# A change to a kernel

A Trainium2 kernel in raw Bass. Each change is traced through the code before it is run; then its result is given, and at the end why.

## The inputs

From the reference program:

~~~python
D_MODEL = 1024
BATCH = 1
SEQ = 512
DEPTH = 1
D_RWKV = D_MODEL
RWKV_HEAD = 64
RWKV_HEADS = D_RWKV // RWKV_HEAD
LORA_W = 64
LORA_A = 64
LORA_G = 128
DECAY_SCALE = math.exp(-0.5)
GN_EPS = 64e-5
D_CONV = D_MODEL
CONV_WIDTH = 31
N_EXPERTS = 64
TOP_K = 8
N_GROUPS = 8
TOPK_GROUPS = 4
D_EXPERT = 256
D_SHARED = 256
ROUTED_SCALE = 2.5
MOE_BLOCK = 1024
N_BRANCH = 2
LN_EPS = 1e-5
RW_SPLITS = (D_RWKV, D_RWKV, D_RWKV, LORA_W, LORA_W, LORA_A, LORA_A, LORA_G)
RW_COLS = sum(RW_SPLITS)
P_TOTAL = RW_COLS + 2 * D_CONV + N_BRANCH * D_MODEL
kernel_name = "hybrid_rwkv7_conformer_moe_encoder"
_drawn_inputs = setup_inputs
def setup_inputs(seed: int = 0) -> dict:
    key = jax.random.key(seed)
    ks = iter(jax.random.split(key, 48))
    L, D, E, F, Fs = DEPTH, D_MODEL, N_EXPERTS, D_EXPERT, D_SHARED
    beta = (8.0 * DEPTH) ** -0.25
    nrm = lambda shape, s: jax.random.normal(next(ks), shape, jnp.float32) * s
    uni = lambda shape, lo, hi: jax.random.uniform(next(ks), shape, jnp.float32, lo, hi)
    gain = lambda shape: 1.0 + nrm(shape, 0.05)
    return {
        "x": nrm((BATCH, SEQ, D), 1.0),
        "c": nrm((BATCH, D), 1.0),
        "ada_w": nrm((L, D, 6 * D), 0.5 * D ** -0.5),
        "ada_b": nrm((L, 6 * D), 0.02),
        "w_in": nrm((L, D, P_TOTAL), D ** -0.5),
        "shift_mu": uni((L, 2, RW_COLS), 0.0, 0.5),
        "w0": uni((L, 2, D_RWKV), -5.0, 1.0),
        "w_up": nrm((L, 2, LORA_W, D_RWKV), 0.1),
        "a0": nrm((L, 2, D_RWKV), 0.2),
        "a_up": nrm((L, 2, LORA_A, D_RWKV), 0.5 * LORA_A ** -0.5),
        "g_up": nrm((L, LORA_G, D_RWKV), LORA_G ** -0.5),
        "k_k": 0.85 + nrm((L, D_RWKV), 0.05),
        "k_a": gain((L, D_RWKV)),
        "r_k": nrm((L, RWKV_HEADS, RWKV_HEAD), 0.1),
        "lnx_w": gain((L, D_RWKV)),
        "lnx_b": nrm((L, D_RWKV), 0.02),
        "conv_w": nrm((L, CONV_WIDTH, D_CONV), CONV_WIDTH ** -0.5),
        "conv_b": nrm((L, D_CONV), 0.02),
        "cnorm_w": gain((L, D_CONV)),
        "cnorm_b": nrm((L, D_CONV), 0.02),
        "cpw_w": nrm((L, D_CONV, D), beta * D_CONV ** -0.5),
        "cpw_b": nrm((L, D), 0.02),
        "gate_b": nrm((L, N_BRANCH, D), 0.1),
        "w_o": nrm((L, D, D), beta * D ** -0.5),
        "ln1_w": gain((L, D)),
        "ln1_b": nrm((L, D), 0.02),
        "router_w": nrm((L, D, E), D ** -0.5),
        "router_b": nrm((L, E), 0.01),
        "exp_gate": nrm((L, E, D, F), D ** -0.5),
        "exp_up": nrm((L, E, D, F), D ** -0.5),
        "exp_down": nrm((L, E, F, D), beta * F ** -0.5),
        "sh_gate": nrm((L, D, Fs), D ** -0.5),
        "sh_up": nrm((L, D, Fs), D ** -0.5),
        "sh_down": nrm((L, Fs, D), beta * Fs ** -0.5),
        "ln2_w": gain((L, D)),
        "ln2_b": nrm((L, D), 0.02),
    }
def setup_inputs(seed=0):
    import zlib
    import numpy as np
    out = dict(_drawn_inputs(seed))
    spreads = {}
    factors = {'lnx_b': 2.804, 'conv_b': 2.867, 'cnorm_b': 3.016, 'ln2_b': 2.943, 'cnorm_w': 2.823}
    for name, (base, spread) in spreads.items():
        noise = np.random.default_rng([zlib.crc32(name.encode()), seed]).standard_normal(out[name].shape)
        drawn = base * np.exp(spread * noise) if base else spread * noise
        out[name] = __import__('jax').numpy.asarray(drawn.astype(out[name].dtype))
    for name, factor in factors.items():
        out[name] = (out[name] * factor).astype(out[name].dtype)
    return out
~~~

## The kernel

This version passes the check below. Parts that the changes do not touch are left out, as marked.

~~~python
from contextlib import ExitStack
import math
import concourse.bass as bass
from concourse import mybir
F32 = mybir.dt.float32
I32 = mybir.dt.int32
F32R = mybir.dt.float32r
ALU = mybir.AluOpType
ACT = mybir.ActivationFunctionType
AX_X = mybir.AxisListType.X
P = 128
T = 512
D = 1024
# ... lines 14 to 22 left out
def hold(pool, sem, value, held):
    pool.wait_ge(sem, value)
    pool.sem_inc(held, 1)
# ... lines 26 to 36 left out
    def wait(self, but=0):
# ... lines 38 to 65 left out
    def keep(ap, base, pattern, mult, op=ALU.is_ge):
# ... lines 67 to 108 left out
def modulation_and_norm(nc, g, x, c, ada_w, ada_b, shift_mu, conv_w, conv_b, cnorm_w, cnorm_b, cpw_b, gate_b,
                        w0, a0, k_k, k_a, r_k, lnx_w, lnx_b, w_in):
    with ExitStack() as ctx:
# ... lines 112 to 240 left out
        def _(v):
# ... lines 242 to 246 left out
            v.sem_inc(rows_read, 1)
# ... lines 248 to 257 left out
            v.sem_inc(rows_read, 1)
# ... lines 259 to 320 left out
def tap_plan():
    work = {"ha": 0.7, "r": 1.7, "k": 1.7, "v": 1.7, "lora": 1.7}
    quota, ends, credit, done = [], [], 0.0, 0
    for n in range(N_U):
        credit += 5.45 + (4.0 if n in MOD_AFTER else 0.0) - 1.3 - (work.get(TILES[n - 1][0], 0.0) if n else 2.5)
        there = 2 * CW * (n // 4)
        q = max(0, min(int(credit / 0.67), there - done, KC * CW - done))
        credit = min(credit - 0.67 * q, 4.0)
        quota.append(q)
        done += q
        while len(ends) < KC // 2 and done >= 2 * CW * (len(ends) + 1):
            ends.append(n)
    assert done == KC * CW
    return quota, ends
def projections_and_conv(nc, g, ada_w, ada_b, w_in, cpw_w, w_up, a_up):
    with ExitStack() as ctx:
# ... lines 337 to 368 left out
        names = """w_high w_low tile_done base_done padded taps conv_done mean_done cent sq_done var_done std_done
            lora_in inb_in wst_in lo_tanh kk_done kk_sq ss_done root_done kk_floor kk_rn zw th logw scanned edone
            exps gauss pchain achain keyed rs_done nrm silu h_high h_split mod_done part_done part_read u_split mrow_done mod_out brow_in""".split()
        S = {n: s.sem(n) for n in names}
# ... lines 373 to 436 left out
        def _(pool):
# ... lines 438 to 440 left out
            def decay_and_rate(d):
                pool.wait_ge(S["th"], 2 * d + 2)
                ch(nc.gpsimd.tensor_scalar(tw[d], tw[d], -DS / 2, -DS / 2, ALU.mult, ALU.add))
                pool.sem_inc(S["logw"], 1)
# ... lines 445 to 451 left out
                nc.gpsimd.tensor_tensor(tw[d], Ls[d], tw[d], ALU.subtract).then_inc(S["edone"], 1)
# ... lines 453 to 544 left out
        def _(act):
# ... lines 546 to 601 left out
            def exps(d):
                act.wait_ge(S["edone"], d + 1)
# ... lines 604 to 643 left out
        def _(v):
# ... lines 645 to 696 left out
            def scan(d):
                v.wait_ge(S["logw"], d + 1)
                r = slice(None) if d == 0 else slice(None, None, -1)
                nc.vector.tensor_tensor_scan(Ls[d][:, r], g["cmask"][:], tw[d][:, r], 0.0, ALU.mult, ALU.add).then_inc(S["scanned"], 1)
# ... lines 701 to 711 left out
            for n in range(N + 1):
# ... lines 713 to 730 left out
                    normal()
                if n == E_CONV + 6:
                    v.wait_ge(S["root_done"], 1)
                    ch(nc.vector.tensor_scalar(nrm, nrm, 1e-12, None, ALU.max))
                    nc.vector.reciprocal(nrm, nrm).then_inc(S["kk_rn"], 1)
                if n == E_CONV + 11:
                    scan(0)
                if n == E_CONV + 13:
                    scan(1)
def constants(nc, g):
    with ExitStack() as ctx:
        s = Scope(nc, ctx, "const")
        ms, done = s.sem("ms"), s.sem("done")
        block = ctx.enter_context(nc.Block())
        @block.gpsimd
        def _(pool):
            nc.gpsimd.memset(g["ident"][:], 0.0).then_inc(ms, 1)
            nc.gpsimd.memset(g["cz"][:], 0.0).then_inc(done, 1)
            nc.gpsimd.memset(g["sel"][:, 0:7], 0.0).then_inc(done, 1)
            nc.gpsimd.memset(g["sel"][:, 7:8], 1.0).then_inc(done, 1)
            nc.gpsimd.memset(g["sel"][:, 8:15], 0.0).then_inc(done, 1)
            nc.gpsimd.memset(g["mean1024"][:], 1.0 / D).then_inc(done, 1)
            nc.gpsimd.memset(g["eps"][:, 0:1], LN_EPS).then_inc(done, 1)
            nc.gpsimd.memset(g["eps"][:, 1:2], 64e-5).then_inc(done, 1)
            pool.wait_ge(ms, 1)
            nc.gpsimd.affine_select(out=g["ident"][:], in_=g["ident"][:], compare_op=ALU.not_equal, fill=1.0, base=0,
                                    pattern=[[-1, P]], channel_multiplier=1).then_inc(done, 1)
NCH = T // C
PAIRS = D // P
JOBS = 2 * PAIRS
DS = math.exp(-0.5)
GN_EPS = 64e-5
HALF_C = C // 2
QUAD = NCH // 2
UNITS = 2
QS = 4
RAS = 3
BL = 16
NB = C // BL
HEADS = [slice(h * HD, (h + 1) * HD) for h in range(2)]
CORNER = BL * C + BL
PLANE = 2 * NB * CORNER
IMAGE = NCH * PLANE
FILL = {0: {"A": (("TQ", 0),), "B": (("Z", 1), ("TV", 0), ("Z", 2)), "C": (("Z", 3), ("MV", 0), ("GB", 2)), "D": (("Z", 4), ("TB", 0)),
            "E": (("Z", 5), ("TK", 0), ("GB", 3), ("ZW", 4)), "F": (("Z", 6), ("GK", 1), ("Z", 7)), "G": (("SS", 2),), "H": (("G", 0),),
            "I": ()},
        1: {"A": (("TQ", 0),), "B": (("Z", 1), ("MEAN", -1), ("Z", 2)), "C": (("Z", 3), ("MV", 0), ("KN", 2)), "D": (("Z", 4), ("TB", 0)),
# ... lines 778 to 784 stand in the diff
            n, k, end = J - 1, k, JOBS
        elif name in BY_PAIR:
            n, k, end = J // 2 + k, 0, PAIRS
        else:
            n, k, end = J + k, 0, JOBS
        if 0 <= n < end:
            yield name, n, k
def order(d):
    return list(range(NCH)) if d == 0 else list(range(NCH - 1, -1, -1))
class UnitUses:
    def __init__(self):
        self.use, self.of, self.taken = {}, {}, 0
        self.take(FIRST)
        for J in range(JOBS):
            for at in "ABCDE":
                self.take(fills(J, at))
            self.take([("AC", J, 0)])
            self.take(fills(J, "F"))
            self.take([("PR", J, 0)])
            for at in "GHI":
                self.take(fills(J, at))
        self.take([("MEAN", PAIRS - 1, 0), ("VAR", PAIRS - 1, 0), ("DV", PAIRS - 1, 0)])
    def take(self, keys):
        for key in keys:
            if key[0] != "Z":
                self.use[key] = (self.taken % UNITS, self.taken // UNITS)
                self.of[self.use[key]] = key
                self.taken += 1
def rwkv(nc, g, w_up, a_up, g_up):
    plan = UnitUses()
    uses = plan.use
    with ExitStack() as ctx:
        s = Scope(nc, ctx, "rwkv")
        inb = [g["inb0"]] + [s.sb(f"inb{i}", [P, 3, T]) for i in range(1, 3)]
        lo = g["lo"]
        wst = [g["wst0"], s.sb("wst1", [P, 2, P])]
        gst = s.sb("gst", [P, P])
        par, lnx = g["par"], g["lnx"]
        kk = [g["kk0"], s.sb("kk1", [P, T])]
        sq, sq2 = g["sq"], s.sb("sq2", [P, T])
        nrm, rn, dev, rd = (s.sb(n, [P, QUAD, 2]) for n in ("nrm", "rn", "dev", "rd"))
        tw, ta, lw, Ls, Es = (s.sb(n, [P, T]) for n in ("tw", "ta", "lw", "Ls", "Es"))
        eE, eN, eL = (s.sb(n, [P, T]) for n in ("eE", "eN", "eL"))
        kd = g["kd"]
        bb = s.sb("bb", [P, T])
        bon = [s.sb(f"bon{i}", [P, T]) for i in range(3)]
        gbuf = [s.sb(f"gbuf{i}", [P, T]) for i in range(2)]
# ... lines 832 to 845 left out
        W, AC, RP = (s.sb(n, [P, NCH, 2, C]) for n in ("W", "AC", "RP"))
        Sb = s.sb("Sb", [P, 2, C])
        yf, fsq, yn = (s.sb(n, [P, T]) for n in ("yf", "fsq", "yn"))
        fin = [s.sb(f"fin{i}", [P, 2, T]) for i in range(2)]
        mlow, mup, mg, side, eye, sum64, mean64, cmask = (g[n] for n in MASKS)
        unit = [s.ps(f"unit{i}", (P, 2, 512)) for i in range(UNITS)]
        sbank, ybank, tbank, xbank = (s.ps(n) for n in ("sbank", "ybank", "tbank", "xbank"))
        X = xbank[:, 0:BL * BL].rearrange("p (i j) -> p i j", i=BL)
        full = [s.sem(f"full{i}") for i in range(UNITS)]
        free = [s.sem(f"free{i}") for i in range(UNITS)]
        names = """gst_ready kk_sq th logw scanned edone kk_done exps
            bd_ready masks unit_mat zeroed cleared ra_read rat_ready dumped0 dumped1 blocks solved stored landed0 landed1 start_ready u_full u_read t_full tn_ready tt_ready t5a t5d ac_dve
            s_full s_ready ys_done y_full y_read rkk bon_done gm_done cent squared rn_ready rd_ready merged
            vchain pchain achain""".split()
        S = {n: s.sem(n) for n in names}
        in_ready = [s.sem(f"in_ready{i}") for i in range(3)]
        wst_ready, fin_ready = ([s.sem(f"{n}{i}") for i in range(2)] for n in ("wst_ready", "fin_ready"))
        block = ctx.enter_context(nc.Block())
        def rep(ap, n):
            a = ap.unsqueeze(1)
            return a.broadcast_to([P, n] + list(ap.shape[1:]))
        def flat(ap):
            return ap.rearrange("p a t -> p (a t)")
        def wait_full(eng, key):
            u, n = uses[key]
            eng.wait_ge(full[u], n + 1)
            return unit[u]
        def wait_read(eng, key):
            u, n = uses[key]
            eng.wait_ge(free[u], n + 1)
        def now_read(ins, key):
            ins.then_inc(free[uses[key][0]], 1)
        def rows_of(image, d, c):
            return bass.AP(image.tensor, d * IMAGE + c * NB * CORNER, [[C, HD], [PLANE, NCH], [1, C]])
        def corners_of(image, first, n):
            return bass.AP(image.tensor, first * CORNER, [[CORNER, n], [C, BL], [1, BL]])
        def per_head(ap):
            return ap.rearrange("p (h c) -> p h c", h=2)[:, :, 0]
        @block.sync
        def _(sp):
            sp.sem_inc(in_ready[0], 48)
            sp.sem_inc(wst_ready[0], 64)
            def load_inputs(p):
                if p >= 3:
                    wait_full(sp, ("TV", 2 * (p - 3), 0))
                    sp.wait_ge(S["bon_done"], p - 2)
# ... lines 892 to 899 stand in the diff
            def load_gate(p):
                if p >= 1:
                    wait_read(sp, ("G", p - 1, 0))
                sp.dma_start(gst[:], g_up[0, :, p * P:(p + 1) * P]).then_inc(S["gst_ready"], 16)
            def load_fin(p):
                if p >= 2:
                    sp.wait_ge(S["merged"], p - 1)
                sp.dma_start(fin[p % 2][:, 0], g["gate"][0, p]).then_inc(fin_ready[p % 2], 16)
                sp.dma_start(fin[p % 2][:, 1], g["yb"][p]).then_inc(fin_ready[p % 2], 16)
            def from_gram(s, d):
                if d == 0:
                    sp.wait_ge(S["ra_read"], 2 * s + 1)
                    src = RAs[(2 * s) % RAS]
                else:
                    sp.wait_ge(S["rat_ready"], s + 1)
                    src = RAT
                if s >= 1:
                    sp.wait_ge(S["blocks"], 32 * s)
                for c in range(2):
                    sp.dma_start(rows_of(g["gram"], d, c), src[HEADS[c]]).then_inc(S[f"dumped{d}"], 16)
            def blocks_of(s, d):
                sp.wait_ge(S[f"dumped{d}"], 32 * (s + 1))
                if s >= 1:
                    sp.wait_ge(S["solved"], s)
                sp.dma_start(XR[HEADS[d]], corners_of(g["gram"], d * HD, HD)).then_inc(S["blocks"], 16)
            def to_images(s):
                if s == 0:
                    sp.wait_ge(S["cleared"], 64)
                else:
                    sp.wait_ge(S["landed0"], 32 * s)
                    sp.wait_ge(S["landed1"], 32 * s)
                sp.wait_ge(S["solved"], s + 1)
                sp.dma_start(corners_of(g["solved"], 0, P), XS[:]).then_inc(S["stored"], 16)
                sp.wait_ge(S["stored"], 16 * (s + 1))
                if s >= 1:
                    wait_full(sp, ("AC", 2 * (s - 1), 0))
                for c in range(2):
                    sp.dma_start(land[0][HEADS[c]], rows_of(g["solved"], 0, c)).then_inc(S["landed0"], 16)
                if s >= 1:
                    sp.wait_ge(S["u_full"], 4 * s - 1)
# ... lines 940 to 947 stand in the diff
            sp.wait_ge(S["zeroed"], 4)
            for d in range(2):
                for c in range(2):
                    sp.dma_start(rows_of(g["solved"], d, c), Us[0][0][HEADS[c]]).then_inc(S["cleared"], 16)
            load_gate(0)
            load_fin(0)
            load_fin(1)
            to_images(0)
            for p in range(PAIRS - 1):
                if p + 2 < PAIRS:
                    load_inputs(p + 2)
                for d in range(2):
                    from_gram(p + 1, d)
                    blocks_of(p + 1, d)
                if p >= 2:
                    load_fin(p)
                load_gate(p + 1)
                to_images(p + 1)
            load_fin(PAIRS - 1)
        @block.gpsimd
        def _(pool):
            ch = Chain(pool, S["pchain"])
            def v3(ap):
                return ap.rearrange("p (n c) -> p n c", c=C)
            def decay_and_rate(q):
                p, d = divmod(q, 2)
                pool.wait_ge(S["th"], q + 1)
# ... lines 975 to 980 stand in the diff
                nc.gpsimd.tensor_tensor(Es[:], Ls[:], lw[:], ALU.subtract).then_inc(S["edone"], 1)
            def bonus_terms(p):
                if p >= 1:
                    wait_read(pool, ("BO", p - 1, 0))
                ch(nc.gpsimd.tensor_tensor(sq[:], inb[p % 3][:, 0], kd[:, 0], ALU.mult))
                nc.gpsimd.tensor_scalar(sq[:], sq[:], par[:, p, 7:8], None, ALU.mult).then_inc(S["rkk"], 1)
            def keys(q):
                p, d = divmod(q, 2)
                kp, Qq, Kq = kk[p % 2], QR[q % QS], KB[q % QS]
                if d == 0:
                    wait_read(pool, ("KN", p, 0))
                ch(nc.gpsimd.tensor_tensor(bb[:], bb[:], kp[:], ALU.mult))
                if q >= QS:
                    wait_read(pool, ("PR", q - QS, 0))
                pool.wait_ge(S["exps"], q + 1)
                ch.mark(nc.gpsimd.tensor_tensor(Qq[:, 0], v3(kp[:]), v3(eE[:]), ALU.mult))
                ch.mark(nc.gpsimd.tensor_tensor(Kq[:, 1], v3(bb[:]), v3(eN[:]), ALU.mult))
                ch.mark(nc.gpsimd.tensor_tensor(Qq[:, 1], v3(inb[p % 3][:, 0]), v3((eL if d == 0 else eE)[:]), ALU.mult))
                ch(nc.gpsimd.tensor_tensor(Kq[:, 0], v3(kd[:, d]), v3(eN[:]), ALU.mult))
                pool.sem_inc(S["bd_ready"], 1)
            def bonus(p):
                wait_read(pool, ("BO", p, 0))
                ch(nc.gpsimd.tensor_tensor(bon[p % 3][:], bon[p % 3][:], inb[p % 3][:, 2], ALU.mult))
                nc.gpsimd.tensor_scalar(bon[p % 3][:], bon[p % 3][:], lnx[:, 1, p:p + 1], None, ALU.add).then_inc(S["bon_done"], 1)
            def gates(p):
                wait_read(pool, ("G", p, 0))
                pool.wait_ge(fin_ready[p % 2], 32 * (p // 2 + 1))
                nc.gpsimd.tensor_tensor(gbuf[p % 2][:], gbuf[p % 2][:], fin[p % 2][:, 0], ALU.mult).then_inc(S["gm_done"], 1)
            def level_masks():
                for d, (low, high) in enumerate(((mlow, mup), (mup, mlow))):
                    ch.mark(nc.gpsimd.memset(mj[d][:, 1], 0.0))
                    for b in range(2):
                        ch.mark(nc.gpsimd.tensor_scalar(mj[d][:, 0, b], low[:, 4], side[:, b:b + 1], -1.0, ALU.mult, ALU.mult))
                    ch.wait()
                    ch(nc.gpsimd.memset(mj[d][:, 1, d], -1.0))
# ... lines 1016 to 1032 stand in the diff
                if J + 3 < JOBS:
                    decay_and_rate(J + 3)
                if J + 3 < JOBS:
                    keys(J + 3)
                if d == 1:
                    gates(p)
                else:
                    if p + 1 < PAIRS:
                        bonus_terms(p + 1)
                    bonus(p)
        @block.tensor
        def _(pe):
            def begin(key):
                u, n = uses[key]
                if n > 0:
                    pe.wait_ge(free[u], n)
                    name, k, _ = plan.of[u, n - 1]
                    if name == "AC":
                        pe.wait_ge(S["ac_dve"], k + 1)
                return unit[u]
            def end(ins, key):
                ins.then_inc(full[uses[key][0]], 1)
            def mm(out, lhsT, rhs, start=True, stop=True):
                return nc.tensor.matmul(out, lhsT, rhs, start=start, stop=stop)
            def add(out, lhsT, rhs, start):
                return nc.tensor.matmul(out, lhsT, rhs, start=start, stop=True, skip_group_check=True)
            def crossed():
                return [(i, h, c) for i in range(QUAD) for h in range(2) for c in range(2)]
            def low_rank(key):
                q = key[1]
                p, d = divmod(q, 2)
                pe.wait_ge(wst_ready[p % 2], 64 * (p // 2 + 1))
                o = begin(key)
                for h in range(2):
                    ts = slice(h * T // 2, (h + 1) * T // 2)
                    for w in range(2):
                        hs = HEADS[d if w == 0 else 1 - d]
                        ins = mm(o[:, w, ts], wst[p % 2][hs, w], lo[hs, w, ts])
                end(ins, key)
            def norm_kk(key):
                pe.wait_ge(S["kk_sq"], key[1] + 1)
                o = begin(key)
                for b in range(QUAD):
                    ins = mm(o[:, 0, 2 * b:2 * b + 2], sq2[:, b * P:(b + 1) * P], per_head(sum64[:]))
                end(ins, key)
            def mean(key):
                pe.wait_ge(S["y_read"], key[1] + 1)
# ... lines 1080 to 1086 left out
            def spread(key):
                name, p, _ = key
                pe.wait_ge(S["rn_ready" if name == "KN" else "rd_ready"], p if name == "KN" else p + 1)
                o, src = begin(key), rn if name == "KN" else rd
# ... lines 1091 to 1094 left out
            def bonus(key):
                pe.wait_ge(S["rkk"], key[1] + 1)
# ... lines 1097 to 1100 left out
            def gram(key):
                name, q, _ = key
                of = 1 if name == "GB" else 0
                pe.wait_ge(S["bd_ready"], q + 1)
# ... lines 1105 to 1109 left out
            def turn(key):
                name, J, _ = key
                p = J // 2
                if name == "TV":
                    pe.wait_ge(in_ready[p % 3], 48 * (p // 3 + 1))
# ... lines 1115 to 1121 left out
            def values(key):
                _, J, _ = key
                wait_read(pe, ("TV", J - J % 2, 0))
                wait_read(pe, ("GK", J, 0))
# ... lines 1126 to 1160 left out
            def read_out(J):
# ... lines 1162 to 1165 left out
                wait_read(pe, ("GB", J, 0))
# ... lines 1167 to 1205 left out
            def product(key):
                {"TV": turn, "TQ": turn, "TK": turn, "TB": turn, "MV": values, "GB": gram, "GK": gram, "ZW": low_rank, "SS": norm_kk, "BO": bonus,
                 "G": gate, "MEAN": mean, "VAR": variance, "DV": spread, "KN": spread}[key[0]](key)
# ... lines 1209 to 1214 left out
            for key in FIRST:
# ... lines 1216 to 1247 left out
        def _(act):
# ... lines 1249 to 1251 left out
            def squares(p):
                act.wait_ge(in_ready[p % 3], 48 * (p // 3 + 1))
                act.wait_ge(S["bd_ready"], 2 * (p - 1))
                nc.scalar.activation(kk[p % 2][:], inb[p % 3][:, 1], ACT.Copy, scale=par[:, p, 4:5]).then_inc(S["kk_done"], 1)
                nc.scalar.activation(sq2[:], inb[p % 3][:, 1], ACT.Square, scale=par[:, p, 4:5]).then_inc(S["kk_sq"], 1)
            def tanh_parts(key):
                q = key[1]
                p, d = divmod(q, 2)
                act.wait_ge(S["edone"], q)
# ... lines 1261 to 1265 left out
                act.sem_inc(S["th"], 1)
            def exps(q):
                act.wait_ge(S["edone"], q + 1)
# ... lines 1269 to 1274 left out
                act.sem_inc(S["exps"], 1)
            def gram_half(key):
                q = key[1]
                o = wait_full(act, key)[:].rearrange("p h (i a t) -> p h i a t", i=QUAD, a=2)
                nc.scalar.activation(RAs[q % RAS][:].rearrange("p (h i) t -> p h i t", h=2), o[:, :, :, 0], ACT.Copy).then_inc(S["ra_read"], 1)
            def last_level(J):
                act.wait_ge(S["t_full"], 2 * J + 2)
                d = J % 2
                rows, cs = slice(d * HALF_C, (d + 1) * HALF_C), slice((1 - d) * HALF_C, (2 - d) * HALF_C)
                nc.scalar.activation(Tts[d][rows, :, cs], tbank[rows].rearrange("p (n t) -> p n t", n=NCH)[:, :, cs], ACT.Copy).then_inc(S["t5a"], 1)
# ... lines 1285 to 1289 left out
                nc.scalar.activation(Sb[:, (n + 1) % 2], sbank[:, c * C:(c + 1) * C], ACT.Copy,
                                     scale=GC[:, J % 8, c:c + 1]).then_inc(S["s_ready"], 1)
            def square_centred(p):
                act.wait_ge(S["cent"], p + 1)
                nc.scalar.activation(fsq[:], yf[:], ACT.Square).then_inc(S["squared"], 1)
            def root(key):
                o = wait_full(act, key)
                src = o[:, 0, 0:2 * QUAD].rearrange("p (b h) -> p b h", h=2)
                now_read(nc.scalar.activation(nrm[:], src, ACT.Sqrt) if key[0] == "SS" else
                         nc.scalar.activation(dev[:], src, ACT.Sqrt, bias=g["eps"][:, 1:2]), key)
            def fill(J, at):
                for key in fills(J, at):
                    name, n, k = key
                    if name == "Z" and k < NCH - 1:
                        next_state(n, k)
                    elif name != "Z":
                        read(key)
            def read(key):
                name, n, _ = key
                if name in ("SS", "VAR"):
                    root(key)
                elif name == "GB":
                    gram_half(key)
                elif name in ("KN", "DV", "GK", "MEAN"):
                    pass
                elif name == "TQ":
                    copied(key, W[:, :, 0].rearrange("p (h i) t -> p h i t", h=2), by_head(wait_full(act, key)))
                elif name == "MV":
                    copied(key, W[:, :, 1], wait_full(act, key)[:, 0].rearrange("p (n t) -> p n t", n=NCH), scale=-1.0)
                elif name == "TB":
                    copied(key, RBs[n % QS][:, :, 1].rearrange("p (h i) t -> p h i t", h=2), by_head(wait_full(act, key)))
                elif name in ("TV", "TK"):
                    copied(key, (Vtm if name == "TV" else Kt)[:].rearrange("p (h i) t -> p h i t", h=2), by_head(wait_full(act, key)))
                elif name == "ZW":
                    tanh_parts(key)
                elif name == "BO":
                    if n >= 3:
                        act.wait_ge(S["merged"], n - 2)
                    copied(key, bon[n % 3][:], wait_full(act, key)[:, 0])
                elif name == "G":
                    if n >= 2:
                        act.wait_ge(S["merged"], n - 1)
                    copied(key, gbuf[n % 2][:], wait_full(act, key)[:, 0])
            for done in ("th", "exps"):
                act.sem_inc(S[done], 2)
            for done in ("kk_done", "kk_sq"):
# ... lines 1336 to 1344 stand in the diff
            for J in range(JOBS):
                p, d = divmod(J, 2)
                fill(J, "A")
                if J + 3 < JOBS:
                    exps(J + 3)
                fill(J, "B")
                if d == 1 and p >= 1:
                    square_centred(p - 1)
                fill(J, "C")
                fill(J, "D")
                last_level(J)
                if d == 0 and p + 2 < PAIRS:
                    squares(p + 2)
                fill(J, "E")
                o = wait_full(act, ("AC", J, 0))
                copied(("AC", J, 0), AC[:, QUAD:NCH].rearrange("p u a t -> p (u a t)"), o[:, 1])
                fill(J, "F")
                fill(J, "G")
                fill(J, "H")
                next_state(J, 0)
                fill(J, "I")
            for n in range(1, NCH - 1):
                next_state(JOBS - 1, n)
            square_centred(PAIRS - 1)
            root(("VAR", PAIRS - 1, 0))
        @block.vector
        def _(v):
            ch = Chain(v, S["vchain"])
            v.sem_inc(S["scanned"], 2)
            def norm_inverse(p):
                wait_read(v, ("SS", p, 0))
                ch(nc.vector.tensor_scalar(nrm[:], nrm[:], 1e-12, None, ALU.max))
                nc.vector.reciprocal(rn[:], nrm[:]).then_inc(S["rn_ready"], 1)
            def inverse_deviation(p):
                wait_read(v, ("VAR", p, 0))
                nc.vector.reciprocal(rd[:], dev[:]).then_inc(S["rd_ready"], 1)
            def normed_keys(p):
                o = wait_full(v, ("KN", p, 0))
                v.wait_ge(S["kk_done"], p + 1)
                now_read(nc.vector.tensor_tensor(kk[p % 2][:], kk[p % 2][:], o[:, 0], ALU.mult), ("KN", p, 0))
            def scan(q):
                v.wait_ge(S["logw"], q + 1)
                v.wait_ge(S["exps"], q)
                r = slice(None) if q % 2 == 0 else slice(None, None, -1)
                nc.vector.tensor_tensor_scan(Ls[:, r], cmask[:], lw[:, r], 0.0, ALU.mult, ALU.add).then_inc(S["scanned"], 1)
            def gram_read(key):
                name, q, _ = key
                d = q % 2
                if name == "GB":
                    v.wait_ge(S["ra_read"], q + 1)
# ... lines 1395 to 1402 left out
            def turn_gram(q):
                nc.vector.transpose(RAT[:].rearrange("p n t -> p (n t)"), RAs[q % RAS][:].rearrange("p n t -> p (n t)")).then_inc(S["rat_ready"], 1)
# ... lines 1405 to 1419 left out
            def solve(ks):
                for k in ks:
                    shape = [P, k, BL - k]
                    part = tmp[:, 0:k, 0:BL - k]
                    ch(nc.vector.tensor_tensor(part, XR[:, 0:k, k:k + 1].broadcast_to(shape), X[:, k:k + 1, k:BL].broadcast_to(shape), ALU.mult))
                    ch(nc.vector.tensor_tensor(X[:, 0:k, k:BL], X[:, 0:k, k:BL], part, ALU.subtract))
                    if k == 1:
                        nc.vector.tensor_copy(XS[:], X).then_inc(S["solved"], 1)
            def output(p):
                v.wait_ge(S["y_full"], 2 * p + 2)
                nc.vector.tensor_copy(yf[:], ybank[:]).then_inc(S["y_read"], 1)
            def centre(key):
                o = wait_full(v, key)
                now_read(nc.vector.tensor_tensor(yf[:], yf[:], o[:, 0], ALU.subtract), key)
                wait_read(v, key)
                v.sem_inc(S["cent"], 1)
            def merge(p, part):
                if part == 0:
                    o = wait_full(v, ("DV", p, 0))
                    now_read(nc.vector.tensor_tensor(yn[:], yf[:], o[:, 0], ALU.mult), ("DV", p, 0))
                    wait_read(v, ("DV", p, 0))
                elif part == 1:
                    v.wait_ge(S["bon_done"], p + 1)
                    ch(nc.vector.scalar_tensor_tensor(yn[:], yn[:], lnx[:, 0, p:p + 1], bon[p % 3][:], ALU.mult, ALU.add))
                elif part == 2:
                    v.wait_ge(S["gm_done"], p + 1)
                    ch(nc.vector.tensor_tensor(yn[:], yn[:], gbuf[p % 2][:], ALU.mult))
                else:
                    v.wait_ge(fin_ready[p % 2], 32 * (p // 2 + 1))
                    nc.vector.tensor_tensor(g["u1T"][:, p], yn[:], fin[p % 2][:, 1], ALU.add).then_inc(S["merged"], 1)
            def below(J, level):
                v.wait_ge(S["u_full"], 2 * J + level + 1)
                d = J % 2
                if level == 0:
                    half = slice(d * BL, (d + 1) * BL)
                    nc.vector.tensor_tensor(Us[d][0][:].rearrange("p n (b t) -> p n b t", b=2)[:, :, :, half], tbank[:].rearrange("p (n b t) -> p n b t", n=NCH, b=2)[:, :, :, half],
                                            narrow(d, half), ALU.mult).then_inc(S["u_read"], 1)
                else:
                    cs = slice(d * HALF_C, (d + 1) * HALF_C)
                    nc.vector.tensor_scalar(Us[d][1][:, :, cs], tbank[:].rearrange("p (n t) -> p n t", n=NCH)[:, :, cs],
                                            mj[d][:, 1, d, 0:1], None, ALU.mult).then_inc(S["u_read"], 1)
            def in_pairs(ap):
                return ap.rearrange("p n (b t) -> p (n b) t", b=2)
            def narrow(d, half):
                return rep(mj[d][:, 0, :, half], NCH)
            def raise_level(J):
                Tt = Tts[J % 2]
                v.wait_ge(S["t_full"], 2 * J + 1)
                half = slice((1 - J % 2) * BL, (2 - J % 2) * BL)
                part = in_pairs(Tt[:])[:, :, half]
                nc.vector.tensor_tensor(part, part, in_pairs(tbank[:].rearrange("p (n t) -> p n t", n=NCH))[:, :, half], ALU.add).then_inc(S["tt_ready"], 1)
                v.wait_ge(S["tt_ready"], J + 1)
                turned(Tn, Tt).then_inc(S["tn_ready"], 1)
            def last_level(J):
                v.wait_ge(S["t_full"], 2 * J + 2)
                d = J % 2
# ... lines 1476 to 1493 stand in the diff
                p, d = divmod(J, 2)
                merging = d == 0 and p >= 2
                solving = d == 1 and p + 1 < PAIRS
                if solving:
                    solve_first(p + 1)
                    solve(range(15, 9, -1))
                below(J, 0)
                if d == 0:
                    start(J + 1)
                else:
                    if p >= 1:
                        centre(("MEAN", p - 1, 0))
                raise_level(J)
                if d == 1 and p + 2 < PAIRS:
                    normed_keys(p + 2)
                if solving:
                    solve((9, 8))
                below(J, 1)
                if d == 0 and J + 2 < JOBS:
                    gram_read(("GB", J + 2, 0))
                if merging:
                    merge(p - 2, 1)
                    merge(p - 2, 2)
                if solving:
                    solve((7, 6))
                last_level(J)
                if merging:
                    merge(p - 2, 3)
                if solving:
                    solve(range(5, 0, -1))
                if d == 0 and J + 3 < JOBS:
                    gram_read(("GB", J + 3, 0))
                    turn_gram(J + 3)
                o = wait_full(v, ("AC", J, 0))
                nc.vector.tensor_copy(AC[:, 0:QUAD].rearrange("p u a t -> p (u a t)"), o[:, 0]).then_inc(S["ac_dve"], 1)
                if J + 1 < JOBS:
                    gram_read(("GK", J + 1, 0))
                if d == 0 and p >= 1:
                    output(p - 1)
                o = wait_full(v, ("PR", J, 0))[:].rearrange("p b (i a t) -> p b i a t", i=QUAD, a=2)
                nc.vector.tensor_tensor(RP[:, :, 0].rearrange("p (i b) t -> p b i t", b=2),
                                        QR[J % QS][:, 1].rearrange("p (i b) t -> p b i t", b=2), o[:, :, :, 0], ALU.subtract)
                now_read(nc.vector.tensor_tensor(RP[:, :, 1].rearrange("p (i b) t -> p b i t", b=2),
                                                 rep(rep(eye[:], QUAD), 2), o[:, :, :, 1], ALU.subtract), ("PR", J, 0))
                if d == 1 and p >= 1:
                    inverse_deviation(p - 1)
                if J + 4 < JOBS:
                    scan(J + 4)
                if d == 0 and p + 2 < PAIRS:
                    norm_inverse(p + 2)
# ... lines 1544 to 1573 left out
def mix_and_route(nc, g, x, w_o, ln1_w, ln1_b, router_w, router_b, sh_gate, sh_up, sh_down):
    with ExitStack() as ctx:
        s = Scope(nc, ctx, "mix")
        wo = s.sb("wo", [P, KC, D])
        rows = s.sb("rows", [P, 5, D])
# ... lines 1579 to 1601 left out
        before = s.sb("before", [P, P])
# ... lines 1603 to 1623 left out
        def _(sp):
# ... lines 1625 to 1628 left out
            for n, vec in enumerate((mod[2 * D:3 * D], ln1_w[0], ln1_b[0], mod[4 * D:5 * D], mod[3 * D:4 * D])):
                sp.dma_start(rows[:, n], row_of(vec)).then_inc(rows_in, 16)
# ... lines 1631 to 1642 left out
        def _(pool):
# ... lines 1644 to 1667 left out
            for t in range(TT):
                pool.wait_ge(u2_normed, t + 1)
                nc.gpsimd.tensor_tensor(xs[:, t], u2n[:, t % 2], rows[:, 3], ALU.mult).then_inc(scaled, 1)
                pool.wait_ge(scaled, t + 1)
                nc.gpsimd.tensor_tensor(xs[:, t], xs[:, t], rows[:, 4], ALU.add).then_inc(u2_ready, 1)
# ... lines 1673 to 1738 left out
        def _(v):
            ch = Chain(v, dve)
            v.wait_ge(rows_in, 80)
            ch.mark(nc.vector.tensor_scalar(rows[:, 0], rows[:, 0], 1.0, None, ALU.add))
            ch(nc.vector.tensor_scalar(rows[:, 3], rows[:, 3], 1.0, None, ALU.add))
# ... lines 1744 to 1752 left out
            for t in range(TT):
                v.wait_ge(mixed, t + 1)
                for h in range(2):
                    hs_ = slice(h * 512, (h + 1) * 512)
                    nc.vector.tensor_tensor(tmp[:, hs_], bank[2 * t + h][:], rows[:, 0, hs_], ALU.mult).then_inc(mix_read, 1)
# ... lines 1758 to 1760 left out
                ch(nc.vector.tensor_tensor(tmp[:], tmp[:], rows[:, 1], ALU.mult))
                ch(nc.vector.tensor_tensor(g["x1"][:, t], tmp[:], rows[:, 2], ALU.add))
# ... lines 1763 to 1772 left out
            for t in range(TT):
# ... lines 1774 to 1788 left out
                v.sem_inc(a_ready, 1)
# ... lines 1790 to 1805 left out
            v.sem_inc(nb_ready, 1)
# ... lines 1807 to 1823 left out
            v.sem_inc(m_ready, 1)
# ... lines 1825 to 1830 left out
def moe(nc, g, exp_gate, exp_up, exp_down, ln2_w, ln2_b):
    with ExitStack() as ctx:
# ... lines 1833 to 1839 left out
        S_ = s.sb("S", [P, TT, P], BF16)
# ... lines 1841 to 1873 left out
        def _(sp):
# ... lines 1875 to 1887 left out
            def ups(b):
                for k in range(2):
                    e = expert(sp, b + 1 + k)
                    sp.wait_ge(w_split, 4 * (b + k))
                    load_up(b + 1 + k, 1 - k, e)
# ... lines 1893 to 1897 left out
            with sp.Fori(0, TRIPS) as i:
                with sp.If(2 * i + 1 < m):
                    ups(2 * i + 2)
# ... lines 1901 to 1948 left out
        def _(pe):
# ... lines 1950 to 1985 left out
            for sem in (hm_done, y0_read, y1_read):
                pe.sem_inc(sem, 1)
# ... lines 1988 to 2056 left out
        def _(v):
# ... lines 2058 to 2069 left out
            def rows(b, q):
                v.wait_ge(i_done, b + 1)
                ch(nc.vector.tensor_reduce(val[:, bass.ds(b, 1)].rearrange("p a c -> p (a c)"), pI[:, 0:GRP * GCOLS].rearrange("p (a c) -> p a c", a=GRP), AX_X, ALU.add))
                nc.vector.tensor_scalar(idx[q][:], val[:, bass.ds(b, 1), 0], float(NO_ROW), None, ALU.add).then_inc(i_ready, 1)
# ... lines 2074 to 2093 left out
            for b in range(2):
                match(b, b)
                rows(b, b)
# ... lines 2097 to 2099 left out
            rows(2, 0)
            def first():
# ... lines 2102 to 2105 left out
                rows(3, 1)
            def body(b, p, i):
# ... lines 2108 to 2112 left out
                rows(b + 3, 1 - p)
# ... lines 2114 to 2125 left out
def last_norm(nc, g, out):
    with ExitStack() as ctx:
        s = Scope(nc, ctx, "last")
        rows = g["last_rows"]
# ... lines 2130 to 2175 left out
        def _(v):
            ch = Chain(v, dve)
            for t in range(TT):
# ... lines 2179 to 2189 left out
                ch(nc.vector.tensor_tensor(acc[:, t], acc[:, t], rows[:, 0], ALU.mult))
# ... lines 2191 to 2201 left out
            ch(nc.vector.tensor_tensor(acc[:, t], acc[:, t], rows[:, 1], ALU.mult))
            nc.vector.tensor_tensor(acc[:, t], acc[:, t], rows[:, 2], ALU.add).then_inc(last_ready, 1)
        @block.gpsimd
        def _(pool):
            def shift_rows(t):
                pool.wait_ge(normed, t + 1)
                nc.gpsimd.tensor_tensor(acc[:, t], acc[:, t], rows[:, 1], ALU.mult).then_inc(scaled, 1)
                pool.wait_ge(scaled, t + 1)
                nc.gpsimd.tensor_tensor(acc[:, t], acc[:, t], rows[:, 2], ALU.add).then_inc(out_ready, 1)
# ... lines 2211 to 2290 left out
~~~

## The check

Each version is built for the chip and then run in the instruction-level simulator with its race detector on. The run must end, and the outputs must be finite and agree with the reference within bounds. A version can fail by a data race, a semaphore race, a deadlock, NaN or inf, wrong values, a read of memory that it has not written, or a refusal by the build. The simulator fills memory that was never written with NaN and refuses most reads of bytes that still belong to an earlier tile. The race detector takes semaphore waits and drains, with what follows from them, as order. Queue order serves between TensorE's matmuls and transposes, except in the row-tile case below; on another engine it does not order a compute instruction's write after an earlier compute instruction's read, whatever the distance. It also counts as data races, when nothing orders them, two engines on one PSUM bank and 32-partition quadrant, reads included; two matmuls from different row tiles of one tiling mode into one bank and quadrant; and two Pool instructions in which different Q7 cores both read or both write the same 16 partitions, the cores being counted from each operand's start partition. A wait on an engine's compute instruction covers its earlier compute instructions. Most reads of SBUF or PSUM bytes last written under another tensor's name are refused, padding included.

## Change 1, to the kernel above

~~~diff
--- before.py
+++ after.py
@@ -778,7 +778,7 @@
             "E": (("Z", 5), ("TK", 0), ("ZW", 4)), "F": (("Z", 6), ("VAR", -1), ("GK", 1), ("Z", 7)), "G": (("BO", 1),), "H": (),
             "I": (("DV", -1),)}}
 BY_PAIR = ("MEAN", "VAR", "DV", "SS", "KN", "BO", "G")
-FIRST = (("GB", 0, 0), ("GB", 1, 0), ("GK", 0, 0), ("SS", 1, 0), ("ZW", 2, 0), ("KN", 1, 0), ("BO", 0, 0), ("ZW", 3, 0))
+FIRST = (("GB", 0, 0), ("GB", 1, 0), ("GK", 0, 0), ("ZW", 2, 0), ("SS", 1, 0), ("KN", 1, 0), ("BO", 0, 0), ("ZW", 3, 0))
 def fills(J, at):
     for name, k in FILL[J % 2][at]:
         if name == "Z":
@@ -892,8 +892,12 @@
                     sp.wait_ge(S["bd_ready"], 2 * (p - 2))
                 if p >= 2:
                     sp.wait_ge(S["th"], 2 * (p - 1))
+                rows(p)
+                ups(p)
+            def rows(p):
                 for j in range(3):
                     sp.dma_start(inb[p % 3][:, j], g["rkv"][j, p]).then_inc(in_ready[p % 3], 16)
+            def ups(p):
                 for d in range(2):
                     for w, up in enumerate((w_up, a_up)):
                         sp.dma_start(wst[p % 2][HEADS[d if w == 0 else 1 - d], w], up[0, d, :, p * P:(p + 1) * P]).then_inc(wst_ready[p % 2], 16)
@@ -940,8 +944,9 @@
                     sp.wait_ge(S["start_ready"], 2 * s)
                 for c in range(2):
                     sp.dma_start(land[1][HEADS[c]], rows_of(g["solved"], 1, c)).then_inc(S["landed1"], 16)
+            ups(1)
             from_gram(0, 0)
-            load_inputs(1)
+            rows(1)
             from_gram(0, 1)
             blocks_of(0, 0)
             blocks_of(0, 1)
@@ -975,6 +980,7 @@
                 nc.gpsimd.tensor_scalar(lw[:], tw[:], -DS / 2, -DS / 2, ALU.mult, ALU.add).then_inc(S["logw"], 1)
                 ch.mark(nc.gpsimd.tensor_scalar(kd[:, d], ta[:], par[:, p, 5:6], par[:, p, 6:7], ALU.mult, ALU.add))
                 ch(nc.gpsimd.tensor_scalar(bb[:], ta[:], 0.5, 0.5, ALU.mult, ALU.add))
+                pool.wait_ge(in_ready[p % 3], 48 * (p // 3 + 1))
                 ch(nc.gpsimd.tensor_tensor(kd[:, d], kd[:, d], inb[p % 3][:, 1], ALU.mult))
                 pool.wait_ge(S["scanned"], q + 1)
                 pool.wait_ge(S["logw"], q + 1)
@@ -1016,17 +1022,17 @@
                     ch.mark(nc.gpsimd.tensor_scalar(mj[d][:, 1, d], mj[d][:, 1, d], side[:, 1 - d:2 - d], None, ALU.mult))
                 ch.wait()
                 pool.sem_inc(S["masks"], 1)
+            for done in ("bd_ready", "logw", "edone"):
+                pool.sem_inc(S[done], 2)
+            pool.sem_inc(S["rkk"], 1)
             for d in range(2):
                 for level in range(2):
                     nc.gpsimd.memset(Us[d][level][:], 0.0).then_inc(S["zeroed"], 1)
-            for done in ("logw", "edone", "bd_ready"):
-                pool.sem_inc(S[done], 2)
-            pool.sem_inc(S["rkk"], 1)
             ch(nc.gpsimd.memset(I16[:], 0.0))
             nc.gpsimd.affine_select(out=I16[:], in_=I16[:], compare_op=ALU.not_equal, fill=1.0, base=0,
                                     pattern=[[1, BL], [-1, BL]], channel_multiplier=0).then_inc(S["unit_mat"], 1)
+            level_masks()
             decay_and_rate(2)
-            level_masks()
             keys(2)
             for J in range(JOBS):
                 p, d = divmod(J, 2)
@@ -1336,9 +1342,9 @@
                 act.sem_inc(S[done], 1)
             read(("GB", 0, 0))
             read(("GB", 1, 0))
+            read(("ZW", 2, 0))
             squares(1)
             read(("SS", 1, 0))
-            read(("ZW", 2, 0))
             read(("BO", 0, 0))
             exps(2)
             read(("ZW", 3, 0))
@@ -1476,18 +1482,20 @@
                 rows, cs = slice(HD + d * HALF_C, HD + (d + 1) * HALF_C), slice((1 - d) * HALF_C, (2 - d) * HALF_C)
                 nc.vector.tensor_copy(Tts[d][rows, :, cs], tbank[rows].rearrange("p (n t) -> p n t", n=NCH)[:, :, cs]).then_inc(S["t5d"], 1)
             gram_read(("GB", 0, 0))
+            v.wait_ge(S["ra_read"], 2)
+            turn_gram(1)
             gram_read(("GB", 1, 0))
-            turn_gram(1)
             gram_read(("GK", 0, 0))
-            norm_inverse(1)
+            scan(2)
             v.wait_ge(S["unit_mat"], 1)
             solve_first(0)
-            solve(range(15, 9, -1))
+            solve(range(15, 12, -1))
+            norm_inverse(1)
+            solve(range(12, 8, -1))
             normed_keys(1)
-            scan(2)
-            solve(range(9, 0, -1))
+            solve(range(8, 0, -1))
+            scan(3)
             start(0)
-            scan(3)
             v.wait_ge(S["masks"], 1)
             v.wait_ge(S["zeroed"], 4)
             for J in range(JOBS):
~~~

### Trace

1. The hunks in order. (a) `FIRST`: `("ZW", 2, 0)` moves before `("SS", 1, 0)`; this renumbers PSUM units. (b) `load_inputs` is split into `rows(p)` (inb, `in_ready`) and `ups(p)` (wst, `wst_ready`). (c) The sync prologue issues `ups(1)` first, then `from_gram(0, 0)`, then `rows(1)`. (d) `decay_and_rate` gains a wait on `in_ready[p % 3]`. (e) Pool prologue: the `sem_inc`s go before the `Us` memsets, and `level_masks()` goes before `decay_and_rate(2)`. (f) ScalarE reads ZW2 before `squares(1)`. (g) VectorE prologue: `turn_gram(1)` moves earlier with a wait on `ra_read`, `scan(2)` moves up, `norm_inverse(1)` moves into the solve, and `scan(3)` moves before `start(0)`.

2. Units, from `(self.taken % UNITS, self.taken // UNITS)`: GB0=(0,0), GB1=(1,0), GK0=(0,1), ZW2=(1,1), SS1=(0,2), KN1=(1,2), BO0=(0,3), ZW3=(1,3). The total stays eight, so all uses from J=0 to the last MEAN, VAR and DV keep their numbers. `begin(ZW2)` waits `free[1]`>=1, GB1's read; SS1 waits `free[0]`>=2, GK0's read on VectorE; KN1 waits `free[1]`>=2, ZW2's read on ScalarE; BO0 waits `free[0]`>=3, SS1's read; ZW3 waits `free[1]`>=3, KN1's read. Waits are computed from the same plan, so numbering agrees. Does GB1's release cover ScalarE's half? `gram_read` has `v.wait_ge(S["ra_read"], q + 1)` before its reads, so yes. The exact release lines inside `tanh_parts` are left out and unchanged.

3. Does ZW2 have its weights? `low_rank` waits `wst_ready[1]`>=64; `ups(1)` issues 2×2 DMAs of 16, which is 64. The Trainium skill's DMA page says that only the full increment means that the data landed; 64 needs all four. `wst[1]` is `wst1`, new in this scope, with no earlier reader. For p>=2 `load_inputs` keeps its waits above `rows(p)` and `ups(p)`, and the order of issue is unchanged.

4. What did the old order imply that is now lost? ZW2 used to come after SS1, which needs `kk_sq`>=2, hence `squares(1)`, hence `in_ready[1]`>=48. So `th`>=3 implied that `inb[1]` had landed, and Pool's read `inb[p % 3][:, 1]` in `decay_and_rate(2)` rested on that. Now ZW2 may finish before `rows(1)` is even issued. The added `pool.wait_ge(in_ready[p % 3], 48 * (p // 3 + 1))` sits directly before that read: 48 on semaphore 1 for p=1, and 96 on semaphore 0 for p=3. Later Pool reads (`keys`, `bonus`) follow on the same queue after that wait. `squares` and TV have their own waits. That closes the lost order.

5. Can the new wait be met by another load's increments? `rows(4)` raises `in_ready[1]` from 48 to 96. It is issued after `bon_done`>=2 and `bd_ready`>=4; the latter comes after `keys(3)`, which is after both Pool waits of pair 1. The value 48 is therefore consumed before new increments start. The same shape holds for p=3 against p=6.

6. Can the new wait hang in the loop? For q=6 at Pool J=3 it needs `load_inputs(3)`, in sync trip p=1 after `to_images(1)`. `to_images(1)` needs `solved`>=2 (VectorE J=1), AC0, `u_full`>=3 and `start_ready`>=2; none depends on Pool J=3. `load_inputs(3)` needs `bon_done`>=1, from Pool J=0. ZW6 needs the weights that the same load issues after its rows, so `th`>=7 already demanded that point. For the last pair, p=7, the relation is the same. No new cycle.

7. The prologue, run for a deadlock. Pool: sem_incs give `bd_ready`, `logw`, `edone` 2 and `rkk` 1. PE runs GB0, GB1; ScalarE copies both halves (`ra_read` 2). VectorE: `gram_read` GB0, wait 2, `turn_gram(1)`, GB1, GK0. Sync: `ups(1)`, the first dump at `ra_read`>=1, `rows(1)`, the second dump at `rat_ready`>=1. ZW2 then goes, and `tanh_parts` needs `edone`>=2, already there; `th` becomes 3. Pool, after `level_masks`, does the `lw` op (`logw` 3). `scan(2)` needs `logw`>=3 and `exps`>=2, so it runs. VectorE solves 15..13; `norm_inverse(1)` needs `free[0]`>=3, which is SS1 read by ScalarE after `squares(1)`, fed by `rows(1)`. Then `rn_ready` 1 lets KN1 run. BO0 needs only `rkk` 1 and `free[0]` 3. `normed_keys(1)` follows on VectorE.

8. Is `scan(3)` before `start(0)` safe? It needs `logw`>=4 and `exps`>=3. `exps(2)` follows BO0's read and `edone`>=3, which follows `scanned`>=3. `logw` 4 comes from `decay_and_rate(3)` at Pool J=0, after `keys(2)`, which needs KN1's read and `exps`>=3. `th`>=4 needs ZW3, whose unit is freed by KN1's read. None of these depends on `start(0)`. `solved` is incremented at k=1, ahead of `scan(3)`, so sync moves too.

9. Solve ranges: 15..13, 12..9, 8..1. Together they are 15 down to 1, each once, the same as before.

10. Races in moved instructions. `turn_gram(1)` reads `RAs[1]`, written by ScalarE's second half-copy; the added wait for 2 orders it. It writes RAT for the first time; the dump waits `rat_ready`. `scan(3)` overwrites `Ls` after Pool's subtraction and ScalarE's exponents, through `exps`>=3. `decay_and_rate(3)` overwrites `lw`: `scan(2)`'s read is covered by Pool's wait `scanned`>=3, and Pool's own read by `edone`, `exps` and the wait in `keys(2)`. `tw` and `ta` are rewritten by `tanh_parts(3)` after `edone`>=3, which covers Pool's earlier readers. The interleaved `norm_inverse(1)` touches `nrm` and `rn`, not X or XR.

11. Does any consumer of the early `sem_inc`s rely on `Us` being zeroed? Sync waits `zeroed` 4 itself, and VectorE waits `masks` and `zeroed` before the J loop. `bd_ready` 2 and `rkk` 1 stand for data from the earlier block. `level_masks` writes `mj` and `decay_and_rate(2)` writes `lw`, `kd`, `bb`, `Es`: disjoint, so their swap is harmless.

12. No operand, dtype or size is new, and no tile is added. The riskiest access is Pool's read of `inb[1]`, now ahead of the old implied order; the added `in_ready` wait closes it. The ordering cycles traced all open. `start`, `tanh_parts` and part of the PE body are left out and unchanged. The forecast is a pass.

Verdict before the run: it passes the check (chance of passing: 89 in 100).

### Result

The version passed the check. It also gave the right result on a Trainium2 chip.

## Why change 1 passed

A near version failed with a data race:

~~~text
RaceCondition: Single-core race (core 0)
READ(rwkv_inb1) without proper synchronization with prior op WRITE(rwkv_inb1) that updates rwkv_in_ready1 to 32, but this READ only waited on rwkv_in_ready1 >= 0 since its last clear or decrement (8 increments before that are not counted). The prior op is SDMA packets on HWDGE queue of SP (qSPDynamicHW) engines 0,1,2,3,4,5,6,7,8,9,10,11,12,13,14,15 (#144 on engine 0).
[cut]
~~~

From that version to this one:

~~~diff
--- before.py
+++ after.py
@@ -981,4 +981,5 @@
                 ch.mark(nc.gpsimd.tensor_scalar(kd[:, d], ta[:], par[:, p, 5:6], par[:, p, 6:7], ALU.mult, ALU.add))
                 ch(nc.gpsimd.tensor_scalar(bb[:], ta[:], 0.5, 0.5, ALU.mult, ALU.add))
+                pool.wait_ge(in_ready[p % 3], 48 * (p // 3 + 1))
                 ch(nc.gpsimd.tensor_tensor(kd[:, d], kd[:, d], inb[p % 3][:, 1], ALU.mult))
                 pool.wait_ge(S["scanned"], q + 1)
~~~

The weak place is Pool's read of `inb[p % 3][:, 1]` in `decay_and_rate(2)`. In the old order ("ZW", 2, 0) stood behind ("SS", 1, 0), and `norm_kk` waits for `kk_sq`, which `squares(1)` raises only after `in_ready[1]` reaches 48. So `th` at 3 implied that the pair's rows had landed.

The change moves ZW2 ahead of SS1 in `FIRST`, moves `read(("ZW", 2, 0))` ahead of `squares(1)`, and issues `ups(1)` before `rows(1)`. `th` then implies only that the weights landed. The added `pool.wait_ge(in_ready[p % 3], 48 * (p // 3 + 1))` restores the order directly; for p=1 it is 48 on `in_ready[1]`, three DMAs of 16.

The near version differs by that line alone. Its message names a READ of `rwkv_inb1` against an SDMA WRITE that brings `rwkv_in_ready1` to 32, the second of the three loads, which is `inb[1][:, 1]`, with the reader's wait at 0. The message does not name the reader, but the one added line is a wait on Pool, and this multiply is the only Pool instruction in the printed block that reads `inb[p % 3][:, 1]`. The rule, that only the DMA's full completion count means that the data landed, comes from the Trainium skill's DMA page; here the message has the reader's wait at 0, with no chain left to order it.

The trace in hindsight. Step 4 decided it: it found that `th` no longer implies landed rows and closed it with the added wait. The near version's run confirms that the loss was real. Steps 5 and 6 rightly cleared the wait's value and its cycles; the pass settles both for the simulator, and the prologue order of steps 7 and 8 too. Step 10's count of `scanned`, `exps` and `edone` agrees with the printed waits. Steps 2 and 12 left `tanh_parts` and parts of the PE body unread, and said so.

To carry over. When work is moved ahead of a step that waited for a DMA, list the later readers on other engines that relied on that wait through a semaphore chain, and check that each is still ordered after the full completion count, by a wait of its own engine or through another chain.
